# A change to a kernel

A Trainium2 kernel in raw Bass. Each change is traced through the code before it is run; then its result is given, and at the end why.

## The inputs

From the reference program:

~~~python
D_MODEL = 1024
BATCH = 1
SEQ = 512
DEPTH = 1
SSD_EXPAND = 2
D_INNER = SSD_EXPAND * D_MODEL
SSD_HEAD_DIM = 64
SSD_HEADS = D_INNER // SSD_HEAD_DIM
SSD_GROUPS = 8
SSD_STATE = 128
SSD_CONV = 5
SSD_CHUNK = 128
CONV_DIM = D_INNER + 2 * SSD_GROUPS * SSD_STATE
ATTN_HEAD_DIM = 64
ATTN_Q_HEADS = D_MODEL // ATTN_HEAD_DIM
ATTN_KV_HEADS = 4
ATTN_WIDTH = ATTN_Q_HEADS * ATTN_HEAD_DIM
KV_WIDTH = ATTN_KV_HEADS * ATTN_HEAD_DIM
WINDOW = 128
BLOCK = 128
N_BUCKETS = 32
MAX_DISTANCE = 128
D_FF = 4 * D_MODEL
EPS = 1e-6
IN_SPLITS = (D_INNER, CONV_DIM, 2 * SSD_HEADS, ATTN_WIDTH, KV_WIDTH, KV_WIDTH, 2 * D_MODEL)
N_IN = sum(IN_SPLITS)
N_MEM = 256
MIX_WIDTH = D_MODEL
M_HEADS = 4
M_WIDTH = MIX_WIDTH // 2
M_DV = M_WIDTH // M_HEADS
M_DK = M_DV // 2
CONV_K = 4
CHUNK = 64
F_BIAS_LO = 3.0
F_BIAS_HI = 6.0
A_HEADS = 4
A_DV = 128
A_WIDTH = A_HEADS * A_DV
Q_LORA = 256
KV_LORA = 128
NOPE_DIM = 128
ROPE_DIM = 64
A_QK = NOPE_DIM + ROPE_DIM
ROPE_THETA = 10000.0
X_HEADS = 4
def setup_inputs(seed=0):
    out = dict(first_inputs(seed))
    for name, value in second_inputs(seed + 1).items():
        if name != "x":
            out[name + "_2"] = value
    return out
def setup_inputs(seed=0):
    import zlib
    import numpy as np
    out = dict(_drawn_inputs(seed))
    spreads = {}
    factors = {'d_skip': 2.787,
     'attn_sink': 8.0,
     'norm_mix_g_2': 4.614,
     'conv_b_2': 7.895,
     'b_igate_2': 64.0,
     'm_out_g_2': 8.0,
     'cq_norm_g_2': 8.0,
     'ckv_norm_g_2': 6.325,
     'qk_norm_q_2': 8.0,
     'qk_norm_k_2': 8.0,
     'a_out_g_2': 7.409,
     'norm_x_g_2': 8.0,
     'norm_mem_g_2': 8.0,
     'xq_norm_g_2': 8.0,
     'xk_norm_g_2': 8.0,
     'norm_ffn_g_2': 4.51}
    for name, (base, spread) in spreads.items():
        noise = np.random.default_rng([zlib.crc32(name.encode()), seed]).standard_normal(out[name].shape)
        drawn = base * np.exp(spread * noise) if base else spread * noise
        out[name] = __import__('jax').numpy.asarray(drawn.astype(out[name].dtype))
    for name, factor in factors.items():
        out[name] = (out[name] * factor).astype(out[name].dtype)
    return out
~~~

## The kernel

This version passes the check below. Parts that the changes do not touch are left out, as marked.

~~~python
from contextlib import ExitStack
import numpy as np
import concourse.bass as bass
from concourse import mybir
F32 = mybir.dt.float32
F32R = mybir.dt.float32r
I32 = mybir.dt.int32
ALU = mybir.AluOpType
ACT = mybir.ActivationFunctionType
AX = mybir.AxisListType
P = 128
S = 512
T = S // P
D = 1024
DB = D // P
EPS = 1e-6
NEG = -1e30
D_INNER, GROUPS, STATE, HEADS, HD = 2048, 8, 128, 32, 64
R = HEADS // GROUPS
# ... lines 20 to 36 left out
ARENA = 10240
PIECES = 4
def build_program(nc, io, out):
    ctx = ExitStack()
    with ctx:
        def sb(name, shape, dt=F32):
            return ctx.enter_context(nc.sbuf_tensor(name, shape, dt))
        semaphores = {}
        def sem(name):
            if name not in semaphores:
                semaphores[name] = ctx.enter_context(nc.semaphore(name))
            return semaphores[name]
        table = sb("rel_table", [P, 16])
        warm = sb("warm", [P, 1])
        one = sb("one", [P, 1])
        lstat = sb("latent_stats", [P, 64])
        ident = sb("ident", [P, P])
# ... lines 54 to 59 stand in the diff
        h_hi = sb("h_hi", [P, DB, S], F32R)
        h_lo = sb("h_lo", [P, DB, S], F32R)
        with nc.sbuf_tensor("a_free_hi", [P, 16, S], F32) as a_free_hi, nc.sbuf_tensor("a_free_lo", [P, 16, S], F32) as a_free_lo:
            pass
# ... lines 64 to 75 stand in the diff
        mem_dram = nc.dram_tensor("mem_features_saved", [P, DB * N_MEM], F32)
        def A(off, n):
            return arena[:, off:off + n]
# ... lines 79 to 169 left out
        class Linear:
            made = []
# ... lines 172 to 184 left out
        def column_panels(w, c0, n, width=256):
# ... lines 186 to 198 left out
        L_ssd = []
# ... lines 200 to 280 left out
        def dve_link(ins):
            steps["dve"] += 1
            ins.then_inc(dve_steps, 1)
            nc.vector.wait_ge(dve_steps, steps["dve"])
        def counted(semaphore, before):
            return lambda k: (semaphore, before + k + 1)
        def pe_panel(pe, L, i, j0, X, koff=0, ntok=S, only=None, ready=None, ks=None):
# ... lines 288 to 293 left out
            for j, off in enumerate(L.offs):
# ... lines 295 to 297 left out
                bank = banks[(L.b0 + j0 * L.nb + j) % 4]
# ... lines 299 to 310 left out
        def pe_panel_rows(pe, L, i, X, ready, koff=0):
# ... lines 312 to 326 left out
        def pe_panel_with_root(pe, L, i):
            pe_panel(pe, L, i, i, h_x, only=0)
            root_sum_pe(pe)
# ... lines 330 to 336 stand in the diff
            pe.wait_ge(split_ready, L.p0 + i + 1)
            for j in range(T // 2):
                if only is not None and j != only:
                    continue
# ... lines 341 to 346 stand in the diff
                        for n, (a, b) in enumerate(((xh, wh), (xl, wh), (xh, wl))):
                            mm = pe.matmul(banks[blk % 4][:, t * width:(t + 1) * width], a[:, k, tok], b,
                                           start=(k == 0 and n == 0), stop=(k == L.kb - 1 and n == 2))
                mm.then_inc(acc_ready, 1)
        def pe_linear(pe, L, X, koff=0, ntok=S, ready=None):
# ... lines 352 to 360 left out
        def acc(L, b, p0=0, p1=P, n=S):
# ... lines 362 to 364 left out
        def preload(act, func):
# ... lines 366 to 368 left out
            act.activation(warm[:], one[:], func).then_inc(warmed, 1)
        h_x = (h_hi, h_lo)
# ... lines 371 to 374 left out
        def pe_to_features(pe, src, tiles, nb, ring=banks[4:8], ready=None, first=0):
# ... lines 376 to 385 left out
        def act_to_features(act, dst, d0, nb, gain, tiles, ring=banks[4:8], first=0):
# ... lines 387 to 393 left out
        def dve_to_features(dve, dst, d0, nb, gain, tiles, ring=banks[4:8], first=0):
# ... lines 395 to 420 left out
        def dve_row_stats(dve, n, width, per=1):
# ... lines 422 to 428 left out
            dve.tensor_scalar(var[:, 0:n], src, 1.0 / width, EPS, ALU.mult, ALU.add).then_inc(rs_var, 1)
# ... lines 430 to 500 left out
        def unscaled_act(act, gain, ready, dst=h_x, slow=False):
            for b in range(DB):
                act.wait_ge(*ready(b))
                act.activation(dst[0][:, b, :], xT[:, b, :], ACT.Copy, scale=colv(gain, b)).then_inc(nx_hi, 1)
# ... lines 505 to 513 left out
        def unscaled_dve(dve, gain, b, dst=h_x):
            dve.wait_ge(nx_hi, nx_n["hd"] + 1)
            nx_n["hd"] += 1
            dve.scalar_tensor_tensor(dst[1][:, b, :], xT[:, b, :], colv(gain, b), dst[0][:, b, :].bitcast(F32), ALU.mult, ALU.subtract).then_inc(nx_lo, 1)
# ... lines 518 to 521 left out
        def residual_dve(dve, L, dst, gain, beside=None):
# ... lines 523 to 559 left out
        def start_pe(pe):
            pe.wait_ge(x_scaled, T)
            for b in range(DB + 1):
                if b < DB:
                    pe_to_features(pe, XIN, T, b + 1, first=b)
                if b:
                    pe_panel(pe, L_dt, 0, 0, h_x, ready=counted(tp_free, 0), ks=range(b - 1, b))
        def start_act(act):
            preload(act, ACT.Sqrt)
            act_row_stats(act, [(XIN[:, t, :], XSQUARE[:, t, :]) for t in range(T)], T, x_landed)
        def start_scale_act(act):
# ... lines 571 to 576 stand in the diff
            for t in range(2):
                dve.tensor_scalar(XIN[:, t, :], XIN[:, t, :], rstd[:, t:t + 1], None, ALU.mult).then_inc(x_scaled, 1)
            dve.wait_ge(cols_ready, 1)
            dve_to_features(dve, h_x, 0, DB, gain_of("pre_mix"), T)
# ... lines 581 to 600 left out
        def act_evac(act, L, dst):
            for b in range(L.n * L.nb):
                act.wait_ge(acc_ready, L.b0 + b + 1)
                act.activation(dst(b), acc(L, b), ACT.Copy).then_inc(acc_free, 1)
        o = 0
        DTA = A(o, 256); o += 256
        ADT = A(o, 256); o += 256
        OUTD = A(o, 256); o += 256
# ... lines 609 to 615 stand in the diff
        d_c_h = "p (d c h) -> p d c h"
        def dt_stage_pe(pe):
            ssd_block_pe(pe, 0, 0)
# ... lines 619 to 621 left out
            mm.then_inc(dt_pe, 1)
            pe.wait_ge(cols_ready, 2)
            ssd_block_pe(pe, 0, 1)
            ssd_block_pe(pe, 0, 2)
            pe.wait_ge(dt_dve, 3)
            adt = ADT.rearrange(c_h, c=T)
            for n, m in enumerate((m_le[:], m_ge[:], m_gt[:].bitcast(F32), m_lt[:].bitcast(F32))):
# ... lines 629 to 634 stand in the diff
            act.activation(tmps[7][:, 0:64], colv("a_log", 0, 64), ACT.Exp).then_inc(dt_act, 1)
            act.wait_ge(dt_dve, 1)
            act.activation(tmps[2], tmps[1], ACT.Exp).then_inc(dt_act, 1)
            act.wait_ge(dt_dve, 2)
            act.activation(tmps[4], tmps[3], ACT.Ln).then_inc(dt_act, 1)
            act.wait_ge(dt_pe, 2)
            act.activation(OUTD, banks[5][:, 0:256], ACT.Exp).then_inc(dt_act, 1)
            act.activation(STW, banks[5][:, 256:512], ACT.Exp).then_inc(dt_act, 1)
# ... lines 643 to 646 left out
            act.drain().then_inc(dt_act, 1)
# ... lines 648 to 655 left out
        def dt_stage_dve(dve):
            v, nab, e, u, lnu, d1, m, ea = tmps
            dve.wait_ge(cols_ready, 2)
            dve.wait_ge(dt_pe, 1)
            bias = colv("dt_bias", 0, 64).unsqueeze(1).broadcast_to([P, T, 64])
            dve_link(dve.tensor_tensor(v.rearrange(c_h, c=T), banks[4][:, 0:256].rearrange(c_h, c=T), bias, ALU.add))
            dve.scalar_tensor_tensor(nab, v, -1.0, v, ALU.mult, ALU.min).then_inc(dt_dve, 1)
            dve.wait_ge(dt_act, 2)
            dve.tensor_scalar(u, e, 1.0, None, ALU.add).then_inc(dt_dve, 1)
            dve.wait_ge(dt_act, 3)
            dve.wait_ge(dt_dve, 2)
            softplus_tail(dve, e, u, lnu, d1, m, nab)
            dve_link(dve.scalar_tensor_tensor(DTA, v, 0.0, nab, ALU.max, ALU.add))
# ... lines 669 to 678 stand in the diff
            for d in range(2):
                dve.tensor_tensor(stw[:, d], stw[:, d], dtv[:, :, d, :], ALU.mult)
        PB = [A(SSD_O, 3072).rearrange("p (b s) -> p b s", b=6), A(SSD_O + 3072, 3072).rearrange("p (b s) -> p b s", b=6)]
# ... lines 682 to 692 stand in the diff
        XTOK = [last2[0].rearrange(t_f, t=T), xa[:, 0:1024].rearrange(t_f, t=T)]
        ZTOK = [last2[1].rearrange(t_f, t=T), xa[:, 1024:2048].rearrange(t_f, t=T)]
# ... lines 695 to 698 left out
        def both_states(n):
            return HS[:, n:6 - n:5 - 2 * n, :]
# ... lines 701 to 707 stand in the diff
        hp = "p (h f) -> p h f"
        def head(ap, d, c, g):
            return ap.rearrange(d_c_h, d=2, c=T)[:, d, c, g * R:(g + 1) * R]
        def head_c(ap, d, c, g):
            return ap.rearrange(c_h, c=T)[:, c, d * 32 + g * R:d * 32 + (g + 1) * R]
        def over(ap, n):
            return ap.unsqueeze(2).broadcast_to([P, R, n])
        def masked(m):
            return m[:].unsqueeze(1).broadcast_to([P, R, P])
        def ssd_block(L3, b):
            return L3[b // 2], b % 2
        def conv_center_act(act, g, b):
            L, j = ssd_block(L_ssd[g], b)
            cb = conv_column(g, b)
            act.wait_ge(acc_ready, L.b0 + j + 1)
            act.activation(PB[g % 2][:, b, :], acc(L, j), ACT.Identity, scale=colv(f"conv_w{CONV // 2}", cb),
                           bias=colv("conv_b", cb)).then_inc(conv_raw, 1)
        def conv_column(g, b):
            return (16 + g, 24 + g, 2 * g, 2 * g + 1)[b]
        def conv_dve(dve, g, b):
            L, j = ssd_block(L_ssd[g], b)
            src, dst = acc(L, j), PB[g % 2][:, b, :]
            dve.wait_ge(conv_raw, 4 * g + b + 1)
            mid = CONV // 2
            others = [k for k in range(CONV) if k != mid]
            for k in others:
                s = k - mid
                lo, hi = max(0, -s), S - max(0, s)
                ins = dve.scalar_tensor_tensor(dst[:, lo:hi], src[:, lo + s:hi + s], colv(f"conv_w{k}", conv_column(g, b)), dst[:, lo:hi],
                                               ALU.mult, ALU.add)
                if k != others[-1]:
                    dve_link(ins)
            ins.then_inc(acc_free, 1)
        def conv_act(act, g, b):
            L, j = ssd_block(L_ssd[g], b)
            dst = PB[g % 2][:, b, :]
            if b < 4:
                act.wait_ge(acc_free, L.b0 + j + 1)
                act.activation(dst, dst, ACT.Silu).then_inc(conv_done, 1)
# ... lines 747 to 749 left out
        TOK = ((0, 4), (2, 7), (3, 5))
        def tok_pe(pe, g, which):
            for n in which:
                b, bank = TOK[n]
                pe.wait_ge(conv_done, 4 * g + b + 1)
                if g and n < 2:
                    pe.wait_ge(w2_done, 4 * g)
# ... lines 757 to 761 left out
        def tok_act(act, g, which):
            x_ = XTOK[g % 2]
            dsts = (btok, x_[:, :, 0:128], x_[:, :, 128:256])
            for n in which:
                b, bank = TOK[n]
                act.wait_ge(gt_ready, 3 * g + n + 1)
                act.activation(dsts[n], banks[bank][:].rearrange(t_f, t=T), ACT.Copy).then_inc(gt_done, 1)
# ... lines 769 to 783 left out
        def states_pe(pe, g):
            pe.wait_ge(gt_done, 3 * g + 3)
            pe.wait_ge(xw_done, g + 1)
            for n in range(3):
                for d in range(2):
                    mm = pe.matmul(STATE_BANK[n][:, d * 256:(d + 1) * 256], btok[:, chunk_of(d, n), :], state(d, n), start=True, stop=True)
# ... lines 790 to 795 stand in the diff
                    dve.tensor_copy(both_states(0), src).then_inc(st_done, 1)
                    continue
                dve.wait_ge(st_done, 3 * g + n)
                kept = CHD[:, n, :, g * R:(g + 1) * R].unsqueeze(3).broadcast_to([P, 2, R, HD])
# ... lines 800 to 822 stand in the diff
            u = 4 * g + c
            pe.wait_ge(st_done, 3 * g + 3)
# ... lines 825 to 833 left out
            pe.wait_ge(w2_done, u + 1)
            for h in range(R):
# ... lines 836 to 844 stand in the diff
        def chunk_steps_pool(pool, g, c):
# ... lines 846 to 875 stand in the diff
            dve.wait_ge(df_exp, u + 1)
            dve.wait_ge(df_ready, 2 * u + 2)
            cb = banks[7][:, 0:128].unsqueeze(1).broadcast_to([P, R, P])
            dve_link(dve.tensor_tensor(banks[4][:].rearrange(hl, h=R), ex, cb, ALU.mult))
            dve.wait_ge(dm_done, u + 1)
            dve.tensor_tensor(EX, banks[4][:], DM, ALU.mult).then_inc(w2_done, 1)
        def chunk_out_dve(dve, g, c):
# ... lines 883 to 886 left out
            decay = OUTD.rearrange(d_c_h, d=2, c=T)[:, d0:d1, c, g * R:(g + 1) * R].unsqueeze(3).broadcast_to([P, d1 - d0, R, HD])
            dve.wait_ge(y_ready, u + 1)
            dve.wait_ge(acc_free, L_ssd[g][2].b0 + 2)
# ... lines 890 to 926 left out
        def gate_act(act, L, b, dst, c0):
            act.wait_ge(acc_ready, L.b0 + b + 1)
            act.activation(dst, acc(L, b), ACT.Sigmoid, bias=colv("b_gate", c0 + b)).then_inc(acc_free, 1)
        def attn_gate_act(act, b):
# ... lines 931 to 937 stand in the diff
                pe_panel(pe, L_gate_ssd, b // 2, b // 2, h_x, only=b % 2, ks=ks)
                return
            L, j = ssd_block(L_ssd[g], b)
            if b < 4:
                pe_panel(pe, L, 0, 0, h_x, only=j, ks=ks)
            else:
                pe_panel_tokens(pe, L, 0, 0, h_x, only=j)
# ... lines 945 to 966 stand in the diff
            pe.wait_ge(y_done, 4 * GROUPS)
            gnorm_pe(pe, GROUPS - 1)
            pe_panel(pe, L_ssd_out, 0, 0, a_x, ks=range(0, 2 * GROUPS - 2))
        HIGH_BY_ACT = list(range(L_ssd[1][1].p0, L_gate_ssd.p0)) + [L_attn[1][0].p0, L_attn[1][1].p0] + [L_mlp[0][0][0].p0 + 1, L_u.p0 + 1] + [L.p0 for L in (L_va, L_low, L_vb, *L_gate_m)] + [L_out2.p0 + 2, L_out2.p0 + 3] + list(range(L_kx.p0, L_vx.p0 + 2))
        high_by_act, low_by_dve = sem("high_by_act"), sem("low_by_dve")
        LOW_SHARED = [L_attn[1][0].p0, L_out2.p0 + 2]
        def split_low_dve(dve, panel):
            slot, half = panel % 2, slice(DB * P, DB * 2 * P)
            dve.wait_ge(high_by_act, HIGH_BY_ACT.index(panel) + 1)
            dve.tensor_tensor(w_lo[:, slot, half], raw[:, slot, half], w_hi[:, slot, half].bitcast(F32), ALU.subtract).then_inc(low_by_dve, 1)
        def split_high_act(act, L, i=0):
# ... lines 978 to 980 left out
            act.activation(w_hi[:, slot, 0:size], raw[:, slot, 0:size], ACT.Copy).then_inc(high_by_act, 1)
# ... lines 982 to 987 stand in the diff
            conv_act(act, 0, 4)
            for g in range(GROUPS):
                conv_act(act, g, 5)
                tok_act(act, g, (0, 1))
# ... lines 992 to 1000 stand in the diff
                        split_high_act(act, L_ssd[g + 1][2])
                    if g + 2 < GROUPS and c == 2:
                        split_high_act(act, L_ssd[g + 2][0])
                    if g and c == 0:
                        act_to_features(act, a_x, 2 * g - 2, 2, gnorm_gain(g - 1), T, GN_RING)
# ... lines 1006 to 1014 stand in the diff
                        preload(act, ACT.Exp)
            gate_act(act, L_gate_ssd, 5, SSD_GATE[5], 0)
            preload(act, ACT.Sqrt)
            gnorm_act(act, GROUPS - 1)
            for b in range(6, DB):
                gate_act(act, L_gate_ssd, b, SSD_GATE[b], 0)
            act_to_features(act, a_x, 2 * GROUPS - 2, 2, gnorm_gain(GROUPS - 1), T, GN_RING)
# ... lines 1022 to 1031 stand in the diff
                    if g and c == 0:
                        dve_to_features(dve, a_x, 2 * g - 2, 2, gnorm_gain(g - 1), T, GN_RING)
# ... lines 1034 to 1039 stand in the diff
        YS = A(0, 4096).rearrange("p (b s) -> p b s", b=8)
        mixed = sem("mixed")
# ... lines 1042 to 1091 left out
        def attn_pe(pe, units, mem, hooks=None):
            n0 = at_base["pe"]
            at_base["pe"] += len(units)
            def scores(u):
                n = n0 + u
                if n >= 2:
                    pe.wait_ge(at_m, n - 1)
                w = units[u]
                if "q_ready" in w:
                    pe.wait_ge(*w["q_ready"])
                for i, (qT, kT) in enumerate(w["q"]):
                    mm = pe.matmul(score_bank[n % 2][:, 0:w["n"]], qT, kT, start=(i == 0), stop=(i == len(w["q"]) - 1))
                mm.then_inc(at_s, 1)
# ... lines 1105 to 1195 left out
        br_ready, br_done = sem("br_ready"), sem("br_done")
# ... lines 1197 to 1200 left out
        def bias_act(act):
            act.wait_ge(br_ready, 1)
            act.activation(bias_row[0:16, :], banks[7][0:16, :], ACT.Copy, scale=8.0).then_inc(br_done, 1)
            act.wait_ge(br_done, 1)
# ... lines 1205 to 1221 left out
        def window_units():
            units = []
            for g in range(KV_HEADS):
                for r in range(REP):
                    h = g * REP + r
                    for n in range(T):
                        k0, k1 = max(0, n - 1) * P, min(T, n + 2) * P
                        j0 = k0 - (n - 1) * P
# ... lines 1230 to 1267 left out
        def window_q_act(act, g, b):
            L = L_attn[g][0]
            act.wait_ge(acc_ready, L.b0 + b + 1)
            for i, rows in enumerate(HALVES):
                act.activation(QS[g % 2][rows, 2 * b + i, :], acc(L, b)[rows], ACT.Copy).then_inc(wq_hi, 1)
# ... lines 1273 to 1374 left out
        def mix_act(act):
            for b in range(DB):
                act.wait_ge(mixed, b + 1)
                act.activation(a_hi[:, 8 + b, :], YS[:, b, :], ACT.Copy).then_inc(mix_hi, 1)
            act.wait_ge(mix_lo, DB)
            act.dma_start(XAGAIN, x_in).then_inc(x_loaded, 16)
            for i, gains in enumerate((io["qk_norm_q_2"], io["qk_norm_k_2"])):
                act.dma_start(m_ge[:, i * ROPE:(i + 1) * ROPE], gains[0, NOPE:A_QK].partition_broadcast(P)).then_inc(gains_loaded, 16)
# ... lines 1383 to 1391 left out
        def mix_dve(dve):
            def low(b):
                dve.wait_ge(mix_hi, b + 1)
                dve.tensor_tensor(a_lo[:, 8 + b, :], YS[:, b, :], a_hi[:, 8 + b, :].bitcast(F32), ALU.subtract).then_inc(mix_lo, 1)
# ... lines 1396 to 1428 left out
        def mlp_act(act, k):
            for half in range(2):
                L1, L2 = L_mlp[k][half]
                def high(b):
                    act.wait_ge(acc_free, L1.b0 + b + 1)
                    act.activation(a_hi[:, b, :], SQR[b % 2], ACT.Copy).then_inc(ml_hi, 1)
# ... lines 1435 to 1453 left out
        def mlp_dve(dve, k):
            for half in range(2):
                L1, L2 = L_mlp[k][half]
                n0 = 32 * k + 16 * half
                def low(b):
                    dve.wait_ge(ml_hi, n0 + b + 1)
                    dve.tensor_tensor(a_lo[:, b, :], SQR[b % 2], a_hi[:, b, :].bitcast(F32), ALU.subtract).then_inc(ml_lo, 1)
# ... lines 1461 to 1483 left out
        def split_act(act, src, d, n=S):
            sp_n["act"] += 1
            act.activation(a_hi[:, d, 0:n], src, ACT.Copy).then_inc(sp_hi, 1)
        def split_dve(dve, src, d, n=S):
            sp_n["dve"] += 1
            dve.wait_ge(sp_hi, sp_n["dve"])
            dve.tensor_tensor(a_lo[:, d, 0:n], src, a_hi[:, d, 0:n].bitcast(F32), ALU.subtract).then_inc(sp_lo, 1)
# ... lines 1491 to 1494 left out
        RING = [A(2048, 512), A(2560, 512)]
# ... lines 1496 to 1503 left out
        CONV_IN = [a_free_hi[:, b, :] for b in (13, 14, 5, 6)]
# ... lines 1505 to 1530 left out
        QN, KN = a_free_hi[:, 4:8, :], a_free_lo[:, 4:8, :]
# ... lines 1532 to 1536 left out
        ml = {k: sem("ms_" + k) for k in ("gates", "rows", "rows_in", "conv", "uc", "qk", "act", "dve", "pe", "arg", "exp", "w", "num", "out", "sq", "inverse", "padded", "bc", "head", "ss", "root")}
# ... lines 1538 to 1561 left out
        def rope_tables_act(act):
            act.wait_ge(lt["ang"], 1)
            k, c = A(2176, 128), A(2304, 128)
            for dst, src, sign in ((SINM, k, -1.0), (SINP, k, 1.0), (COS, c, 1.0)):
                act.activation(dst.rearrange("p t f -> p (t f)"), src, ACT.Sin, scale=sign).then_inc(lt["sin"], 1)
# ... lines 1567 to 1584 left out
        def conv_dve2(dve):
# ... lines 1586 to 1588 left out
            for b in range(5):
                if b < 4:
                    dst, src = RING[b % 2], CONV_IN[b]
# ... lines 1592 to 1629 left out
        def gate_rows_dve(dve):
# ... lines 1631 to 1633 left out
            zero = cmask[0:4, 0:1].broadcast_to([4, S])
# ... lines 1635 to 1646 left out
        def tokens_act(act, L, i, dst, func=ACT.Copy, width=None, only=None):
            width = width or L.w
# ... lines 1649 to 1690 left out
        def q_block_act(act, i):
            t, j = i // 2, i % 2
            bank = acc(L_uq, i, 0, P, 384)
# ... lines 1694 to 1744 left out
        def turn_pe(pe, f):
# ... lines 1746 to 1749 left out
            bank = turned_bank(f)
# ... lines 1751 to 1763 left out
        def turned_act(act, f):
            act.wait_ge(lt["turn"], f + 1)
            bank = turned_bank(f)
# ... lines 1767 to 1769 left out
            else:
                dst, gain, t = (QN, "qn", f) if f < 4 else (KN, "kn", f - 6)
# ... lines 1772 to 1784 left out
        def mlstm_pe(pe):
# ... lines 1786 to 1821 left out
            mm.then_inc(ml["rows"], 1)
# ... lines 1823 to 1857 left out
        def mlstm_num_pe(pe, h, part=range(T)):
# ... lines 1859 to 1869 left out
        def mlstm_bc_pe(pe, h):
# ... lines 1871 to 1874 left out
            pe.matmul(BC[h % 2][:], ident[:, h:h + 1].broadcast_to([P, P]), DECAY_ROWS, start=True, stop=True).then_inc(ml["bc"], 1)
        def mlstm_arg_dve(dve, h):
            dve.wait_ge(ml["bc"], h + 1)
            blocks = "p (t f) -> p t f"
            dve.tensor_tensor(MDIAG[h % 2].rearrange(blocks, t=T), BC[h % 2][:].rearrange(blocks, t=T),
                              MMASK.unsqueeze(1).broadcast_to([P, T, P]), ALU.add).then_inc(ml["arg"], 1)
# ... lines 1881 to 1890 left out
        def mlstm_act(act):
# ... lines 1892 to 1930 left out
            act.wait_ge(ml["rows"], 1)
# ... lines 1932 to 2022 left out
        def latent_units():
            units = []
            for h in range(A_HEADS):
                rows = slice(64 * (h % 2), 64 * (h % 2) + 64)
# ... lines 2027 to 2087 left out
        def heads_query_pool(pool):
# ... lines 2089 to 2091 left out
            for h in range(M_HEADS):
                rows = (m_lt[:, 64:65], m_gt[:, 63:64])[h % 2].bitcast(F32)
                pool.tensor_tensor(Q_PADDED[:, h, :], QM[:, h // 2, :], rows.broadcast_to([P, S]), ALU.mult).then_inc(ml["padded"], 1)
        def memory_pool(pool):
# ... lines 2096 to 2099 left out
            for k in parts:
                pool.tensor_tensor(h_hi[:, k, 0:N_MEM], memory[:, k], one[:].unsqueeze(2).broadcast_to([P, 2, N_MEM]), ALU.mult).then_inc(mem_hi, 1)
# ... lines 2102 to 2175 left out
        def key_act(act, i):
            bank = acc(L_kx, i)
            act.wait_ge(acc_ready, L_kx.b0 + i + 1)
            act.activation(XKT[:, :, i * 256:(i + 1) * 256], bank.rearrange("p (t f) -> p t f", t=X_TILES), ACT.Copy)
            act.activation(K_SQ[i], bank, ACT.Square).then_inc(acc_free, 1)
# ... lines 2181 to 2235 left out
        def cross_dve(dve):
            residual_dve(dve, L_out2, a_upper_x, "norm_x", lambda d: split_low_dve(d, L_out2.p0 + 2))
            t_h_f = "p t (h f) -> p t h f"
            for i in range(2):
                dve.wait_ge(acc_free, L_kx.b0 + i + 1)
                dve.tensor_reduce(lstat[:, 4 * i:4 * i + 4], K_SQ[i].rearrange("p (n f) -> p n f", f=X_HD), AX.X, ALU.add).then_inc(xk_red, 1)
# ... lines 2242 to 2247 left out
            for i in range(2):
                for b in (2 * i, 2 * i + 1):
                    dve.wait_ge(acc_free, L_qx.b0 + b + 1)
                    dve.tensor_reduce(lstat[:, 8 + 4 * b:12 + 4 * b], Q_SQ[b].rearrange("p (n f) -> p n f", f=X_HD), AX.X, ALU.add).then_inc(xq_red, 1)
# ... lines 2252 to 2269 left out
        def _(sp):
            cols_sync(sp, first_cols, first_cols_loaded)
            for L in Linear.made:
# ... lines 2273 to 2275 left out
                def load(i, j0):
# ... lines 2277 to 2280 left out
                    dst = raw[:, slot, 0:L.kb * L.w].rearrange("p (k n) -> p k n", k=L.kb)
                    if L.pieces:
                        for at, k, width, c, n, src in L.pieces:
                            part = raw[:, slot, at:at + k * width].rearrange("p (k n) -> p k n", k=k)[:, :, c:c + n]
                            sp.dma_start(part, src).then_inc(raw_landed[slot], 16)
                    elif L.parts == 1:
                        sp.dma_start(dst, L.src(i)).then_inc(raw_landed[slot], 16)
                    else:
                        for half, src in enumerate(L.src(i)):
                            n = L.w // 2
                            sp.dma_start(dst[:, :, half * n:(half + 1) * n], src).then_inc(raw_landed[slot], 16)
# ... lines 2292 to 2299 left out
        def _(pool):
# ... lines 2301 to 2309 left out
            pool.affine_select(out=cmask[:, 384:512], in_=cmask[:, 384:512], compare_op=ALU.is_ge, fill=NEG, base=0,
                               pattern=[[-1, P]], channel_multiplier=1).then_inc(const_made, 1)
            pool.wait_ge(const_made, N_CONST - 2)
            for m, src in ((m_gt, GT), (m_lt, LT)):
# ... lines 2314 to 2321 stand in the diff
                for n, first in enumerate((L_mlp[0][0][0], L_u)):
                    if panel == first.p0 + 2:
                        post_pool(pool, n)
                if panel == L_if.p0:
                    rope_gains_pool(pool)
            def split(idx, slot, size, landed, free):
# ... lines 2328 to 2337 left out
                for k in range(0 if by_act else PIECES):
                    part = slice(k * n, (k + 1) * n)
                    pool.tensor_tensor(w_hi[:, slot, part], raw[:, slot, part], one[:].broadcast_to([P, n]), ALU.mult).then_inc(split_hi, 1)
                shared = isinstance(idx, int) and idx in LOW_SHARED
                for k in range(PIECES // 2 if shared else PIECES):
                    part = slice(k * n, (k + 1) * n)
# ... lines 2344 to 2400 left out
            finish_act(act)
# ... lines 2402 to 2407 stand in the diff
            ssd_stage_dve(dve)
# ... lines 2409 to 2459 left out
    return {"onehot": onehot, "rope_inv": (np.float32(1.0) / np.float32(10000.0) ** step).astype(np.float32)}
# ... lines 2461 to 2467 stand in the diff
        arrays[f"in_{name}"] = a
        io[name] = nc.dram_tensor(f"in_{name}", a.shape, mybir.dt.from_np(a.dtype), kind="ExternalInput").ap()
    out = nc.dram_tensor("out_x", (1, S, D), F32, kind="ExternalOutput").ap()
# ... lines 2471 to 2473 left out
~~~

## The check

Each version is built for the chip and then run in the instruction-level simulator with its race detector on. The run must end, and the outputs must be finite and agree with the reference within bounds. A version can fail by a data race, a semaphore race, a deadlock, NaN or inf, wrong values, a read of memory that it has not written, or a refusal by the build. The simulator fills memory that was never written with NaN and refuses most reads of bytes that still belong to an earlier tile.

## Change 1, to the kernel above

~~~diff
--- before.py
+++ after.py
@@ -54,6 +54,7 @@
         m_le = sb("m_le", [P, P])
         m_ge = sb("m_ge", [P, P])
         cmask = sb("cmask", [P, S])
+        pick = sb("pick", [P, 44])
         raw = sb("w_raw", [P, 2, 2048])
         w_hi = sb("w_hi", [P, 2, 2048], F32R)
         w_lo = sb("w_lo", [P, 2, 2048], F32R)
@@ -64,12 +65,15 @@
         a_hi = sb("a_hi", [P, 16, S], F32R)
         a_lo = sb("a_lo", [P, 16, S], F32R)
         xT = sb("x_features", [P, DB, S])
+        with nc.sbuf_tensor("arena_rounded", [P, ARENA], F32R) as arena_rounded:
+            pass
         arena = sb("arena", [P, ARENA])
         banks = [ctx.enter_context(nc.psum_tensor(f"bank{i}", [P, 512], F32)) for i in range(8)]
         m_gt = sb("m_gt", [P, P], F32R)
         m_lt = sb("m_lt", [P, P], F32R)
         cols = sb("cols", [P, 624])
         small = sb("small", [P, 128])
+        moving = sb("decay_moving", [P, 2 * T - 1, S], F32R)
         ones = one[:].broadcast_to([P, P])
         bias_row_dram = nc.dram_tensor("bias_row", [16, 512], F32)
         bias_dram = nc.dram_tensor("bias_rows", [P + 1, 16, 512], F32)
@@ -330,7 +334,7 @@
             pe_panel(pe, L, i, i, h_x, only=1, ks=range(0, 4))
             root_row_pe(pe)
             pe_panel(pe, L, i, i, h_x, only=1, ks=range(4, DB))
-        def pe_panel_tokens(pe, L, i, j0, X, only=None, width=None):
+        def pe_panel_tokens(pe, L, i, j0, X, only=None, width=None, between=None):
             xh, xl = X
             slot = (L.p0 + j0) % 2
             width = width or L.w
@@ -341,6 +345,8 @@
                 blk = L.b0 + i * L.nb + j
                 pe.wait_ge(acc_free, blk - 3)
                 for t in range(2):
+                    if t and between:
+                        between()
                     tok = slice((2 * j + t) * P, (2 * j + t + 1) * P)
                     for k in range(L.kb):
                         wh, wl = (w[:, slot, k * width:(k + 1) * width] for w in (w_hi, w_lo))
@@ -571,6 +577,12 @@
             act.wait_ge(x_rstd, 1)
             for t in range(2, T):
                 act.activation(XIN[:, t, :], XIN[:, t, :], ACT.Copy, scale=rstd[:, t:t + 1]).then_inc(x_scaled, 1)
+        PICK_J, PICK_G, PICK_RG = pick[:, 0:R], pick[:, R:R + GROUPS], pick[:, 12:44]
+        pick_made = sem("pick_made")
+        def picks_dve(dve):
+            dve.tensor_reduce(PICK_J, ident[:].rearrange("p (m j) -> p j m", j=R), AX.X, ALU.add)
+            dve_link(dve.tensor_reduce(PICK_RG, ident[:].rearrange("p (m j) -> p m j", j=R), AX.X, ALU.add))
+            dve.tensor_reduce(PICK_G, PICK_RG.rearrange("p (r g) -> p g r", g=GROUPS), AX.X, ALU.add).then_inc(pick_made, 1)
         def start_dve(dve):
             dve_row_stats(dve, T, D)
             dve.drain().then_inc(x_rstd, 1)
@@ -609,7 +621,8 @@
         STW = A(o, 256); o += 256
         CHD = A(o, 256).rearrange("p (n d h) -> p n d h", n=T, d=2); o += 256
         SSD_O = o
-        adt_split, dt_dve, dt_act, dt_pe = sem("adt_split"), sem("dt_dve"), sem("dt_act"), sem("dt_pe")
+        dt_dve, dt_act, dt_pe = sem("dt_dve"), sem("dt_act"), sem("dt_pe")
+        cs_ready, cs_hi, cs_lo = sem("cs_ready"), sem("cs_hi"), sem("cs_lo")
         dtT = A(SSD_O, 512)
         tmps = [A(SSD_O + 512 + 256 * i, 256) for i in range(8)]
         c_h = "p (c h) -> p c h"
@@ -629,6 +642,12 @@
                 d = n % 2
                 pe.matmul(banks[5][:, n * 128:(n + 1) * 128], m, adt[:, :, d * 32:d * 32 + 32], start=True, stop=True)
             pe.matmul(banks[6][:, 0:256], ones[:], ADT, start=True, stop=True).then_inc(dt_pe, 1)
+            pe.wait_ge(br_done, 1)
+            for d, m in enumerate((m_le, m_ge)):
+                pe.wait_ge(adt_rows, d + 1)
+                for c in range(T):
+                    mm = pe.matmul(CS_BANK[d][:, c * P:(c + 1) * P], ADT_ROWS[d][:, c * P:(c + 1) * P], m[:], start=True, stop=True)
+                mm.then_inc(cs_ready, 1)
         def dt_stage_act(act):
             act.wait_ge(acc_ready, L_dt.b0 + 1)
             act.activation(dtT[0:64, :], acc(L_dt, 0, 0, 64), ACT.Copy).then_inc(acc_free, 1)
@@ -669,10 +688,9 @@
             ab = ea[:, 0:64].unsqueeze(1).broadcast_to([P, T, 64])
             dve.scalar_tensor_tensor(ADT.rearrange(c_h, c=T), DTA.rearrange(c_h, c=T), -1.0, ab, ALU.mult, ALU.mult).then_inc(dt_dve, 1)
             dve.wait_ge(dt_dve, 3)
-            rounded = a_hi[:, 10, 0:256]
-            dve_link(dve.tensor_copy(rounded, ADT))
-            dve.tensor_copy(ADT_HI, rounded.bitcast(F32))
-            dve.tensor_tensor(ADT_LO, ADT, rounded.bitcast(F32), ALU.subtract).then_inc(adt_split, 2)
+            for d in range(2):
+                rows = ADT.rearrange(c_h, c=T)[:, :, d * 32:d * 32 + 32].unsqueeze(2).broadcast_to([P, T, 4, 32])
+                dve.tensor_copy(ADT_ROWS[d].rearrange("p (c r h) -> p c r h", c=T, r=4), rows).then_inc(adt_rows, 1)
             dve.wait_ge(dt_act, 5)
             dtv = DTA.rearrange("p (c d h) -> p c d h", c=T, d=2)
             stw = STW.rearrange(d_c_h, d=2, c=T)
@@ -682,11 +700,44 @@
         o = SSD_O + 6144
         RF, RB, EX, DM = (A(o + 512 * i, 512) for i in range(4))
         o += 2048
-        ADT_HI, ADT_LO, ADT_BOTH = A(o, 256), A(o + 256, 256), A(o, 512); o += 512
-        DECAYS = [[t[:, b + i, :] for t in (a_hi, a_lo) for b in (10, 12)] for i in range(2)]
-        FAST = GROUPS - 2
-        def masks_made(u):
-            return 4 * min(u + 1, FAST * T) + 2 * max(0, u + 1 - FAST * T)
+        RB_AT = o - 3 * 512
+        BACK = A(o, 512); o += 512
+        ADT_ROWS, adt_rows = [PB[1][:, d, :] for d in range(2)], sem("adt_rows")
+        CS_BANK = (banks[4], banks[7])
+        CS_T, CS_S = [a_lo[:, 12 + d, :] for d in range(2)], [a_hi[:, 12 + d, :] for d in range(2)]
+        STILL = [[arena_rounded[:, SSD_O + 3072 * i + (4 + d) * 512:SSD_O + 3072 * i + (5 + d) * 512] for d in range(2)] for i in range(2)]
+        mv_made, st_made, cs_set, dm_back, dm_min = sem("mv_made"), sem("st_made"), sem("cs_set"), sem("dm_back"), sem("dm_min")
+        def moving_of(c, d):
+            n = 2 * c + d
+            return moving[:, n, :] if n < 2 * T - 1 else arena_rounded[:, RB_AT:RB_AT + 512]
+        def sums_set_pool(pool):
+            plus, zero = (c.unsqueeze(2).broadcast_to([P, 2, S]) for c in (one[:], cmask[:, 0:1]))
+            pool.tensor_tensor(a_lo[:, 12:14, :], zero, plus, ALU.subtract).then_inc(cs_set, 1)
+            pool.tensor_tensor(a_hi[:, 12:14, :], plus, plus, ALU.mult).then_inc(cs_set, 1)
+        def sums_high_act(act):
+            act.wait_ge(cs_set, 2)
+            for d in range(2):
+                act.wait_ge(cs_ready, d + 1)
+                act.activation(CS_T[d][0:64], CS_BANK[d][0:64], ACT.Copy)
+                act.activation(CS_S[d][64:128], CS_BANK[d][64:128], ACT.Copy).then_inc(cs_hi, 1)
+        def sums_low_dve(dve):
+            for d in range(2):
+                dve.wait_ge(cs_hi, d + 1)
+                for part, rows in ((CS_T[d], slice(32, 64)), (CS_S[d], slice(96, 128))):
+                    ins = dve.tensor_tensor(part[rows], CS_BANK[d][rows], part[rows].bitcast(F32), ALU.subtract)
+                ins.then_inc(cs_lo, 1)
+        def moving_pool(pool, g, c):
+            for d in range(2):
+                sums = CS_T[d].bitcast(F32)[:, c * P:(c + 1) * P].unsqueeze(1).broadcast_to([P, R, P])
+                pool.tensor_tensor(moving_of(c, d).rearrange("p (h l) -> p h l", h=R), sums, over(PICK_J, P), ALU.mult).then_inc(mv_made, 1)
+        def still_pool(pool, g, c):
+            if g == 0:
+                pool.wait_ge(pick_made, 1)
+                pool.wait_ge(cs_lo, 2)
+            if g >= 2:
+                pool.wait_ge(df_ready, 8 * (g - 2) + 7)
+            for d in range(2):
+                pool.tensor_tensor(STILL[g % 2][d], CS_S[d].bitcast(F32), PICK_G[:, g:g + 1].broadcast_to([P, S]), ALU.mult).then_inc(st_made, 1)
         assert o <= ARENA, o
         t_f = "p (t f) -> p t f"
         last2 = [t[:, 14:16, :].rearrange("p b s -> p (b s)") for t in (a_free_hi, a_free_lo)]
@@ -701,7 +752,7 @@
         conv_raw, conv_done = sem("conv_raw"), sem("conv_done")
         st_ready, st_done, xw_done = sem("st_ready"), sem("st_done"), sem("xw_done")
         gt_ready, gt_done = sem("gt_ready"), sem("gt_done")
-        df_ready, df_exp, w2_done, r_done = sem("df_ready"), sem("df_exp"), sem("w2_done"), sem("r_done")
+        df_ready, df_exp, w2_done = sem("df_ready"), sem("df_exp"), sem("w2_done")
         dm_part, dm_done = sem("dm_part"), sem("dm_done")
         y_ready, y_done = sem("y_ready"), sem("y_done")
         hl = "p (h l) -> p h l"
@@ -790,6 +841,8 @@
                 mm.then_inc(st_ready, 1)
         def states_dve(dve, g):
             for n in range(3):
+                if n == 2:
+                    chunk_least_dve(dve, g, 0)
                 dve.wait_ge(st_ready, 3 * g + n + 1)
                 src = STATE_BANK[n][:].rearrange("p (d f) -> p d f", d=2)
                 if n == 0:
@@ -800,23 +853,22 @@
                 d_h_f = "p d (h f) -> p d h f"
                 dve_link(dve.tensor_tensor(both_states(n).rearrange(d_h_f, h=R), both_states(n - 1).rearrange(d_h_f, h=R), kept, ALU.mult))
                 dve.tensor_tensor(both_states(n), both_states(n), src, ALU.add).then_inc(st_done, 1)
-        def chunk_scores_pe(pe, g, c):
+        def chunk_decay_pe(pe, g, c):
             u = 4 * g + c
-            pe.wait_ge(r_done, masks_made(u))
+            pe.wait_ge(st_made, 2 * g + 2)
+            if g == 0:
+                pe.wait_ge(mv_made, 2 * c + 2)
             if c == 0:
                 pe.wait_ge(gt_done, 3 * g + 3)
+                pe.wait_ge(st_done, 3 * g + 1)
             else:
                 pe.wait_ge(w2_done, u)
-            if g < FAST:
-                pairs = [(m[:], DECAYS[u % 2][2 * d + i]) for d, m in enumerate((m_gt, m_lt)) for i in range(2)]
-            else:
-                pairs = [(m_gt[:].bitcast(F32), RF), (m_lt[:].bitcast(F32), RB)]
-            for i, (m, decay) in enumerate(pairs):
-                mm = pe.matmul(banks[4][:], m, decay, start=(i == 0), stop=(i == len(pairs) - 1))
+            for d, bank in enumerate((banks[4], banks[7])):
+                mm = pe.matmul(bank[:], STILL[g % 2][d][:, c * P:(c + 1) * P], moving_of(c, d), start=True, stop=True)
             mm.then_inc(df_ready, 1)
-            if c == 0:
-                pe.wait_ge(st_done, 3 * g + 1)
+        def chunk_scores_pe(pe, g, c):
             sl = slice(c * P, (c + 1) * P)
+            pe.wait_ge(dm_back, 4 * g + c + 1)
             pe.wait_ge(conv_done, 4 * g + 2)
             pe.matmul(banks[7][:, 0:128], PB[g % 2][:, 0, sl], PB[g % 2][:, 1, sl], start=True, stop=True).then_inc(df_ready, 1)
         def chunk_out_pe(pe, g, c):
@@ -836,9 +888,13 @@
                 mm = pe.matmul(banks[5][:, h * HD:(h + 1) * HD], EX.rearrange(hl, h=R)[:, h, :], XTOK[g % 2][:, c, h * HD:(h + 1) * HD],
                                start=True, stop=True)
             mm.then_inc(y_ready, 1)
+        def chunk_back_act(act, g, c):
+            u = 4 * g + c
+            act.wait_ge(df_ready, 2 * u + 1)
+            act.activation(BACK, banks[7][:], ACT.Copy).then_inc(dm_back, 1)
         def chunk_act(act, g, c):
             u = 4 * g + c
-            act.wait_ge(df_ready, 2 * u + 1)
+            act.wait_ge(dm_min, u + 1)
             if u >= 1:
                 act.wait_ge(y_ready, u)
             act.activation(EX, banks[4][:], ACT.Exp).then_inc(df_exp, 1)
@@ -846,30 +902,23 @@
             u = 4 * g + c
             if u >= 1:
                 pool.wait_ge(w2_done, u)
-            forward, backward = DM, RF if g < FAST else ADT_BOTH
+            forward, backward = DM, RF
             for dst, m, d in ((forward, m_le, 0), (backward, m_ge, 1)):
                 pool.tensor_tensor(dst.rearrange(hl, h=R), masked(m), over(head_c(DTA, d, c, g), P), ALU.mult).then_inc(dm_part, 1)
             pool.wait_ge(dm_part, 2 * u + 2)
             pool.tensor_tensor(DM, forward, backward, ALU.add).then_inc(dm_done, 1)
-        def chunk_masks_pool(pool, g, c):
-            u = 4 * g + c
-            before = u - (2 if g < FAST else 1)
-            if before >= 0:
-                pool.wait_ge(df_ready, 2 * before + 1)
-            if u == 0:
-                pool.wait_ge(adt_split, 2)
-            if u == FAST * T:
-                pool.wait_ge(dm_done, u)
-            for d, m in enumerate((m_le, m_ge)):
-                made = ((DECAYS[u % 2][2 * d], ADT_HI), (DECAYS[u % 2][2 * d + 1], ADT_LO)) if g < FAST else (((RF, RB)[d], ADT),)
-                for dst, src in made:
-                    pool.tensor_tensor(dst.rearrange(hl, h=R), masked(m), over(head_c(src, d, c, g), P), ALU.mult).then_inc(r_done, 1)
-        masks_before = {}
+        sums_before = {L_ssd[0][2].p0: [(sums_set_pool,)]}
         for g in range(GROUPS):
             p = L_ssd[g][2].p0
-            for k, make, c in ((2, chunk_masks_pool, 0), (3, chunk_steps_pool, 0), (3, chunk_masks_pool, 1), (4, chunk_steps_pool, 1),
-                               (4, chunk_masks_pool, 2), (4, chunk_steps_pool, 2), (4, chunk_masks_pool, 3), (5, chunk_steps_pool, 3)):
-                masks_before.setdefault(p + k, []).append((make, g, c))
+            for k, make, c in ((2, still_pool, 0), (3, chunk_steps_pool, 0), (4, chunk_steps_pool, 1), (4, chunk_steps_pool, 2), (5, chunk_steps_pool, 3)):
+                sums_before.setdefault(p + k, []).append((make, g, c))
+            if g == 0:
+                for c, k in enumerate((2, 3, 4, 4)):
+                    sums_before[p + k].append((moving_pool, g, c))
+        def chunk_least_dve(dve, g, c):
+            u = 4 * g + c
+            dve.wait_ge(dm_back, u + 1)
+            dve.tensor_tensor(banks[4][:], banks[4][:], BACK, ALU.min).then_inc(dm_min, 1)
         def chunk_weights_dve(dve, g, c):
             u = 4 * g + c
             ex = EX.rearrange(hl, h=R)
@@ -931,7 +980,7 @@
             gate_act(act, L_gate_attn[b], 0, ATTN_GATE[b], DB + b)
         START_BLOCKS = (0, 1)
         PE_BLOCKS = ((2,), (3,), (4,), (5,))
-        CONV_BLOCKS = ((0,), (1,), (2,), (3,))
+        CONV_BLOCKS = ((), (1,), (2,), (3,))
         SILU_BLOCKS = ((0,), (1,), (2,), (3, 4))
         def ssd_block_pe(pe, g, b, ks=None):
             if g == GROUPS:
@@ -945,22 +994,29 @@
         def ssd_stage_pe(pe):
             for b in range(3, 6):
                 ssd_block_pe(pe, 0, b)
+            pe.wait_ge(cs_lo, 2)
             for g in range(GROUPS):
                 tok_pe(pe, g, (0, 1))
                 ssd_block_pe(pe, g + 1, START_BLOCKS[0])
                 tok_pe(pe, g, (2,))
                 ssd_block_pe(pe, g + 1, START_BLOCKS[1])
                 states_pe(pe, g)
+                chunk_decay_pe(pe, g, 0)
                 for c in range(T):
-                    chunk_scores_pe(pe, g, c)
                     for b in PE_BLOCKS[c]:
+                        scores = lambda g=g, c=c: chunk_scores_pe(pe, g, c)
+                        if b >= 4 and g + 1 < GROUPS:
+                            L, j = ssd_block(L_ssd[g + 1], b)
+                            pe_panel_tokens(pe, L, 0, 0, h_x, only=j, between=scores)
+                            continue
+                        ssd_block_pe(pe, g + 1, b, range(0, 4))
+                        scores()
                         if g and c == 0:
-                            ssd_block_pe(pe, g + 1, b, range(0, 3))
                             pe.wait_ge(st_done, 3 * g + 3)
                             gnorm_pe(pe, g - 1)
-                            ssd_block_pe(pe, g + 1, b, range(3, DB))
-                        else:
-                            ssd_block_pe(pe, g + 1, b)
+                        ssd_block_pe(pe, g + 1, b, range(4, DB))
+                    if c + 1 < T:
+                        chunk_decay_pe(pe, g, c + 1)
                     chunk_out_pe(pe, g, c)
             for b in range(6, DB):
                 ssd_block_pe(pe, GROUPS, b)
@@ -982,6 +1038,8 @@
         def ssd_stage_act(act):
             for b in range(4):
                 conv_center_act(act, 0, b)
+                if b == 1:
+                    sums_high_act(act)
                 if b:
                     conv_act(act, 0, b - 1)
             conv_act(act, 0, 3)
@@ -992,9 +1050,12 @@
                 if g + 1 < GROUPS:
                     split_high_act(act, L_ssd[g + 1][1])
                 tok_act(act, g, (2,))
+                if g + 1 < GROUPS:
+                    conv_center_act(act, g + 1, 0)
                 preload(act, ACT.Sqrt if g else ACT.Exp)
                 if g:
                     gnorm_act(act, g - 1)
+                chunk_back_act(act, g, 0)
                 for c in range(T):
                     chunk_act(act, g, c)
                     if g + 1 < GROUPS and c == 0:
@@ -1006,9 +1067,13 @@
                     if g + 1 < GROUPS:
                         for b in CONV_BLOCKS[c]:
                             conv_center_act(act, g + 1, b)
+                        if c + 1 < T:
+                            chunk_back_act(act, g, c + 1)
                         for b in SILU_BLOCKS[c]:
                             conv_act(act, g + 1, b)
                     else:
+                        if c + 1 < T:
+                            chunk_back_act(act, g, c + 1)
                         for b in SILU_BLOCKS[c]:
                             gate_act(act, L_gate_ssd, b, SSD_GATE[b], 0)
                     if c + 1 < T:
@@ -1022,10 +1087,14 @@
         def ssd_stage_dve(dve):
             for b in range(4):
                 conv_dve(dve, 0, b)
+                if b == 1:
+                    sums_low_dve(dve)
             for g in range(GROUPS):
                 state_inputs_dve(dve, g)
                 if g:
                     gnorm_dve(dve, g - 1)
+                if g + 1 < GROUPS:
+                    conv_dve(dve, g + 1, 0)
                 states_dve(dve, g)
                 for c in range(T):
                     chunk_weights_dve(dve, g, c)
@@ -1034,6 +1103,8 @@
                     if g + 1 < GROUPS:
                         for b in CONV_BLOCKS[c]:
                             conv_dve(dve, g + 1, b)
+                    if c + 1 < T:
+                        chunk_least_dve(dve, g, c + 1)
                     chunk_out_dve(dve, g, c)
             gnorm_dve(dve, GROUPS - 1)
             dve_to_features(dve, a_x, 2 * GROUPS - 2, 2, gnorm_gain(GROUPS - 1), T, GN_RING)
@@ -2314,8 +2385,8 @@
                 pool.tensor_tensor(m[:], src, one[:].broadcast_to([P, P]), ALU.mult).then_inc(const_made, 1)
             pool.wait_ge(const_made, N_CONST)
             def beside(panel):
-                for make, g, c in masks_before.get(panel, ()):
-                    make(pool, g, c)
+                for make, *at in sums_before.get(panel, ()):
+                    make(pool, *at)
                 if panel == L_out2.p0:
                     heads_query_pool(pool)
                     memory_pool(pool)
@@ -2402,6 +2473,7 @@
         @block.vector
         def _(dve):
             dve.wait_ge(const_made, N_CONST)
+            picks_dve(dve)
             start_dve(dve)
             dt_stage_dve(dve)
             stage_end(dve, "dve")
@@ -2461,7 +2533,7 @@
 def kernel(**inputs):
     import concourse.bacc as bacc
     from concourse.bass_utils import run_bass_kernel_spmd
-    nc = bacc.Bacc("TRN2", target_bir_lowering=False, num_devices=1)
+    nc = bacc.Bacc("TRN2", target_bir_lowering=False, num_devices=1, dynamic_dma_scratch_size=1024)
     arrays, io = {}, {}
     for name, a in {**inputs, **constants()}.items():
         a = np.ascontiguousarray(a)
~~~

### Trace

1. The diff, hunk by hunk.
- `pick` [P,44] fp32; `arena_rounded`, an F32R alias of `arena`; `moving` [P,7,512] F32R.
- `pe_panel_tokens` gains a `between` hook before t=1.
- `picks_dve` builds PICK_J, PICK_RG, PICK_G from `ident`; semaphore `pick_made`.
- `adt_split` goes; `cs_ready`, `cs_hi`, `cs_lo` come.
- `dt_stage_pe` writes CS_BANK (banks 4, 7) from ADT_ROWS, after `br_done` and `adt_rows`.
- `dt_stage_dve` writes ADT_ROWS = PB[1] blocks 0, 1 instead of the hi/lo split.
- BACK replaces ADT_BOTH; CS_T, CS_S in a_lo/a_hi blocks 12, 13; STILL in PB blocks 4, 5; `moving_of(3,1)` in RB; new pool, act and dve helpers.
- `chunk_decay_pe` writes banks 4 and 7; `chunk_back_act` copies bank 7 to BACK; `chunk_least_dve` takes the min into bank 4; `chunk_act` waits on `dm_min`.
- `chunk_steps_pool` always uses RF; `sums_before` replaces `masks_before`.
- Conv block 0 of group g+1 moves ahead of the states; stage orders change.
- DMA scratch 1024 bytes.

2. SBUF space per partition, in bytes. h_hi, h_lo 32768; a_hi, a_lo 65536; xT 16384; arena 40960; raw, w_hi, w_lo 49152: 204800. Small tensors: table 64, warm 4, one 4, lstat 256, ident, m_le, m_ge, m_gt, m_lt 2560, cmask 2048, pick 176, cols 2496, small 512: 8120. `moving` 14336. Total 227256 against 229376 − 1024, about 228,200 usable, leaving about 900 before padding. Lines 79 to 169 are left out. The old total, 212744, fit under about 212,800, so unseen tensors and padding held at most about 100 bytes. It fits. Arena: SSD_O is 1280 if five 256 blocks precede it; o = 1280+6144+2048+512 = 9984 ≤ 10240. RB_AT = o−1536 after the += 2048 is RB's start.

3. Picks. PICK_J[p,j] = (p%4==j); PICK_RG[p,m] = (p//4==m), 32 columns at 12:44; PICK_G[p,g] = ((p//4)%8==g). With rows r·32+h, p//4 = 8r+h//4, so PICK_G selects group h//4 and PICK_J head h%4. `dve_link` covers the PICK_RG read; `still_pool` g=0 waits `pick_made` before any `moving_pool`.

4. Values. CS_BANK[d][(r,h), c·128+l] is the cumulative sum. CS_T rows 0:32 hi, 32:64 lo, 64:128 = −1; CS_S rows 0:64 = +1, 64:96 hi, 96:128 lo. The product is cs[l] − cs[s] for head j of group g. Forward is negative for l>s, backward positive there; with the opposite signs for l<s, the min selects the right one, and the diagonal is near 0. `zero` is `cmask[:,0:1]`, used as zero elsewhere in `gate_rows_dve` on rows 0:4 only; its filling is left out. `sums_low_dve` has one PSUM input, 4-byte, same rows. The values agree.

5. CS banks in the dt stage. Does the write to bank 4 race the DVE read of `banks[4][:, 0:256]`? That read precedes `adt_rows` increments and is linked by `dve_link`; closed by `pe.wait_ge(adt_rows, d + 1)`. Bank 7's reader `bias_act` is covered by `br_done`. ADT_ROWS lies at SSD_O+3072; tmps end at SSD_O+2560, no overlap. ACT reads the banks, DVE waits `cs_hi`, PE waits `cs_lo` 2 before `tok_pe`.

6. ADT_ROWS reuse. PB[1] block 0 is next written by `conv_center_act(act,1,0)`, after `sums_high_act` waited `cs_ready` 2 on the same engine. Closed.

7. STILL in PB blocks 4, 5. `conv_act` b<4 only is printed; blocks 4, 5 go to ZTOK by name, lines 747 to 749 left out. STILL[0] is SSD_O+2048..3072, overlapping tmps[6], tmps[7] (2048..2560). `still_pool` g=0 waits `cs_lo` 2, incremented by DVE in the ssd stage after `stage_end`; ea's last reader was waited by `dt_dve` 3. For g=2: `df_ready` 7 = decay of g=0, c=3 (increments 1,3,5,7 are decays). Exact.

8. `df_ready` order. PE: decay(g,0), scores(0), decay(1), out(0), scores(1)... Decay u gives 2u+1, scores 2u+2. For g=7, b=4,5 fall to the `ks` path, `scores()` called once. In the token path `only=j` gives one t=1, one call.

9. Bank 7. Decay u writes it after `w2_done` u (c>0), which follows the `cb` read. ACT copies after `df_ready` 2u+1; scores waits `dm_back` u+1; DVE reads after 2u+2. For c=0, `gt_done` 3g+3 covers tok copies. `tok_pe` n=1 writes bank 7 after `w2_done` 4g. STATE_BANK's definition is left out. The old code wrote bank 4 at c=0 without `st_done` but bank 7 after `st_done` 3g+1, which points to bank 7 being STATE_BANK[0]; the new wait keeps it.

10. Bank 4. Decay write, then min after `dm_back` u+1 (ACT waited `df_ready`), Exp after `dm_min`, weights after `df_exp`. At c=0, g>0: `gt_done` follows `tok_pe`, which waited `w2_done` 4g. Closed.

11. BACK. Written by ACT for u+1 after `chunk_act` u waited `dm_min` u+1, the completion of its reader. Closed by that wait.

12. RF. Now rewritten each chunk, also g≥6: write u+1 waits `w2_done` u+1, which waited `dm_done` u+1, the add that read RF. RB is written once by `moving_pool` (c=3,d=1); tmps do not reach SSD_O+6656.

13. Deadlock, group g start. DVE: state_inputs, gnorm, `conv_dve(g+1,0)` waits `conv_raw` 4(g+1)+1; ACT issues it after `tok_act(2)`, needing block (g+1,0), which PE issued before `tok_pe(2)`. Counts: group 0 gives 1..4, then block 0 gives 4g+5, blocks 1..3 follow. `gnorm_dve` (g−1) precedes it; its wait on ACT is left out, while `gnorm_act` comes after the conv centre, which needs only earlier DVE results. `states_dve` n=2 waits `dm_back` 4g+1, needing decay, needing `st_done` 3g+1 from n=0. ACT `gnorm_act` precedes back and depends on earlier DVE work. No cycle.

14. Early write of PB[(g+1)%2] block 0. Its last readers are scores and tok of group g−1; `acc_ready` of block (g+1,0) comes from a later matmul, and the Trainium skill, PSUM page, says matmuls complete in program order. Closed.

15. Pool ordering. g=0, p+2: still, moving c0, before splitting panel p+2, which is L_ssd[1][1], needed by START_BLOCKS before decay. `cs_lo` needs conv_dve(0,0..1) and `sums_high_act`, needing `cs_set` at panel p; panel p's split follows, and blocks 0, 1 belong to panel p−2. No cycle. p+3: steps 0, moving 1; p+4: steps 1 waits `w2_done` 1, steps 2 waits `w2_done` 2, then moving 2, 3. `w2_done` 2 needs decay 1 (`mv_made` 4, made) and scores 1, after block 3 half (panel p+2). Decay 2 needs `mv_made` 6 and waits `w2_done` 2 itself; out(0) was issued earlier. Decay 1 precedes out(0), Exp 1 waits `y_ready` 1 from out(0): reachable. Scores 2 sits in block 4, panel p+3, already split. No cycle.

16. CS rows in a_hi/a_lo 12, 13. `act_to_features` with d0 = 2g−2 writes block 12 at g=7, c=0. CS_S's last reader is still(7), before decay(7,0) via `st_made` 16, before `chunk_act`. CS_T is read only in g=0.

17. Weighing. No printed line gives a fault. Riskiest: space with about 1 KiB margin, and STILL aliasing PB blocks 4, 5, closed by `df_ready` 8(g−2)+7. Precision of cumulative differences is carried by hi/lo. The forecast is a pass, with build refusal or a race in unseen lines the remaining risk.

Verdict before the run: it passes the check (chance of passing: 62 in 100).

### Result

The version passed the check. It also gave the right result on a Trainium2 chip.

## Why change 1 passed

A near version read memory that it had not written, or went out of bounds:

~~~text
RuntimeError: Attempt to read data for sbuf tensor a_hi (id: 22) accessed memory that's potentially conflicting with
  - a_free_hi (line 63, 
~~~

From that version to this one:

~~~diff
--- before.py
+++ after.py
@@ -712,6 +712,7 @@
             return moving[:, n, :] if n < 2 * T - 1 else arena_rounded[:, RB_AT:RB_AT + 512]
         def sums_set_pool(pool):
-            pool.memset(a_free_lo[:, 12:14, :], -1.0).then_inc(cs_set, 1)
-            pool.memset(a_free_hi[:, 12:14, :], 1.0).then_inc(cs_set, 1)
+            plus, zero = (c.unsqueeze(2).broadcast_to([P, 2, S]) for c in (one[:], cmask[:, 0:1]))
+            pool.tensor_tensor(a_lo[:, 12:14, :], zero, plus, ALU.subtract).then_inc(cs_set, 1)
+            pool.tensor_tensor(a_hi[:, 12:14, :], plus, plus, ALU.mult).then_inc(cs_set, 1)
         def sums_high_act(act):
             act.wait_ge(cs_set, 2)
~~~

The decay exponent is now one matmul, `STILL[g % 2][d]` against `moving_of(c, d)`. It equals cs[l] − cs[s] only if rows 64:128 of CS_T hold −1 and rows 0:64 of CS_S hold +1. `sums_high_act` writes only `CS_T[d][0:64]` and `CS_S[d][64:128]`, so those constant rows come from `sums_set_pool` alone. `moving_pool` and `still_pool` then read all 128 rows through `a_lo[:, 12 + d, :]` and `a_hi[:, 12 + d, :]`.

The deciding rule comes from the message: for most reads, bytes must last have been written under the tensor name through which they are read. The near version set the constants with `pool.memset` on `a_free_lo` and `a_free_hi`, the F32 tensors allocated over the same bytes. The simulator refused a read of `a_hi` as conflicting with `a_free_hi`. The message does not name the instruction; it is likely `still_pool` reading `CS_S[d].bitcast(F32)`, whose rows 0:64 were last written as `a_free_hi`.

This version writes `a_lo[:, 12:14, :]` as zero − plus and `a_hi[:, 12:14, :]` as plus · plus, under the names that are read. The order holds through `cs_set` 2, `cs_hi`, then `pool.wait_ge(cs_lo, 2)`. The same care shows in STILL, written and read as `arena_rounded`. No chip run of the near version is shown; ±1.0 likely has the same bits under either name.

The trace in hindsight. The forecast was right. Steps 4, 8 to 13 and 15 decided it, but no step asked under which name the constant rows were written, the fault of the near version; step 4 treated only their values.

Step 14 holds for g ≥ 1 and leaves out g=0, where PB[1] block 0 held ADT_ROWS; step 6 covers that case. Step 15 is false in saying that `L_ssd[1][1]` is "needed by START_BLOCKS before decay": `ssd_block` maps blocks 0 and 1 to `L_ssd[1][0]`, while `L_ssd[1][1]` holds blocks 2 and 3, which PE issues after `chunk_decay_pe(pe, 0, 0)`.

Steps 2, 4, 7, 9 and 13 rested on left-out lines; step 9 guessed STATE_BANK[0] is bank 7. The pass settles the space margin (227256 against about 228,200), the zero in `cmask[:, 0:1]` and the STILL aliasing.

To carry over. When a change fills part of a buffer that has an alias over the same bytes (`a_free_hi` over `a_hi`), check that every row later read is written under the name it is read by, constant rows included.
